# A change to a kernel

A Trainium2 kernel in Tile for eight cores. Each change is traced through the code before it is run; then its result is given, and at the end why.

## The inputs

From the reference program:

~~~python
D_MODEL = 1024
BATCH = 1
SEQ = 1024
DEPTH = 1
HEAD_DIM = 64
D_MIX = D_MODEL
GM_GROUPS = 4
GM_WIDTH = GM_GROUPS * HEAD_DIM
GM_CHUNK = 128
NSA_HEADS = 8
NSA_KV_HEADS = 2
NSA_WIDTH = NSA_HEADS * HEAD_DIM
NSA_KV_WIDTH = NSA_KV_HEADS * HEAD_DIM
CMP_BLOCK = 32
CMP_STRIDE = 16
CMP_HIDDEN = 2 * HEAD_DIM
SLC_BLOCK = 64
N_SLC = 16
WINDOW = 512
Q_BLOCK = 128
N_BRANCH = 3
HG_HEADS = 4
HG_WIDTH = HG_HEADS * HEAD_DIM
HG_CHUNK = 64
N_GROUPS = 4
EXPERTS_PER_GROUP = 4
N_EXPERTS = N_GROUPS * EXPERTS_PER_GROUP
TOP_K = 2
D_EXPERT = 512
IN_SPLITS = (GM_WIDTH, GM_WIDTH, NSA_WIDTH) + (NSA_KV_WIDTH,) * 6 + (N_BRANCH * NSA_HEADS,) + (HG_WIDTH,) * 4
IN_COLS = 2 * GM_WIDTH + NSA_WIDTH + 6 * NSA_KV_WIDTH + N_BRANCH * NSA_HEADS + 4 * HG_WIDTH
DEEPNORM_ALPHA = (2.0 * DEPTH) ** 0.25
DEEPNORM_BETA = (8.0 * DEPTH) ** -0.25
LN_EPS = 1e-5
RMS_EPS = 1e-6
NEG_INF = -1e30
FORCE_SELECT = 1e4
kernel_name = 'hybrid_gmlp_nsa_hgrn2_hmoe_deepnorm'
~~~

The reference program's inputs, by name, type and shape, before any split over the cores:

~~~text
x: bfloat16 [1, 1024, 1024]
w_in: bfloat16 [1, 1024, 2840]
gm_v_gain: bfloat16 [1, 256]
gm_v_bias: bfloat16 [1, 256]
gm_w_s: bfloat16 [1, 4, 128, 128]
gm_b_s: bfloat16 [1, 4, 128]
cmp_pos: bfloat16 [1, 2, 32, 64]
cmp_w1: bfloat16 [1, 2, 2048, 128]
cmp_w2: bfloat16 [1, 2, 128, 64]
nsa_gate_b: bfloat16 [1, 24]
hg_lower: bfloat16 [1, 256]
out_gain: bfloat16 [1, 1024]
w_out: bfloat16 [1, 1024, 1024]
ln1_g: bfloat16 [1, 1024]
ln1_b: bfloat16 [1, 1024]
router_group_w: bfloat16 [1, 1024, 4]
router_group_b: bfloat16 [1, 4]
router_expert_w: bfloat16 [1, 1024, 16]
router_expert_b: bfloat16 [1, 16]
exp_w_gate: bfloat16 [1, 16, 1024, 512]
exp_w_up: bfloat16 [1, 16, 1024, 512]
exp_w_down: bfloat16 [1, 16, 512, 1024]
ln2_g: bfloat16 [1, 1024]
ln2_b: bfloat16 [1, 1024]
~~~

## The kernel

This version passes the check below. Parts that the changes do not touch are left out, as marked.

~~~python
import numpy as np
import ml_dtypes
from concourse import mybir, bass
BF = mybir.dt.bfloat16
F32 = mybir.dt.float32
AF = mybir.ActivationFunctionType
OP = mybir.AluOpType
AX = mybir.AxisListType
G8 = [list(range(8))]
NEG = -1e30
ALPHA = 2.0 ** 0.25
LEVELS = (128, 64, 32, 16, 8, 4, 2)
C_ID, C_PT = 0, 128
C_FL, C_EO = 640, 656
C_CQ, C_CK, C_WQ, C_WK, C_TR, C_CMQ = [672 + 128 * i for i in range(6)]
C_HM = 1440
C_CMK = C_HM + 1024
C_IO = C_CMK + 1024
C_TS, C_ON, C_PR, C_R32, C_T11 = C_IO + 256, C_IO + 384, C_IO + 512, C_IO + 536, C_IO + 568
C_END = C_T11 + 11
Q0, K0, W0, X0, VS0, VW0, G0, SW = 0, 128, 256, 384, 512, 577, 642, 648
NT, NT0 = 11, 8
def _consts():
# ... lines 24 to 49 left out
    t[65, C_PT + W0:C_PT + W0 + 128] = 1
    t[66, C_PT + 384:C_PT + 512] = 1
    t[:, C_FL:C_FL + 8] = 1
    t[:64, C_EO] = 1
    t[64:, C_EO + 1] = 1
    t[:, C_R32:C_R32 + 32] = np.where(np.arange(32) % 8 == 0, 0, 1)[None, :]
    t[:, C_T11:C_T11 + 11] = 128 * np.arange(11)[None, :]
    return t.astype(ml_dtypes.bfloat16)
def input_shard_spec():
    return {}
def kernel(tc, ins, outs):
    nc = tc.nc
    out = outs[0]
    V, A, P, T, S = nc.vector, nc.scalar, nc.gpsimd, nc.tensor, nc.sync
    pid = nc.partition_id()
    grp = pid // 2
    par = pid % 2
    ctab = nc.inline_tensor(_consts(), name="ctab")
    w_in = ins["w_in"][0]
    from contextlib import ExitStack
    es = ExitStack()
    with es:
        const = es.enter_context(tc.sbuf_pool(name="const", bufs=1))
        es1 = ExitStack()
        ph1 = es1.enter_context(tc.sbuf_pool(name="ph1", bufs=1))
        wk = es1.enter_context(tc.sbuf_pool(name="wk", bufs=2))
        psw = es1.enter_context(tc.psum_pool(name="psw", bufs=5))
        pss = es1.enter_context(tc.psum_pool(name="pss", bufs=3))
        def bank():
            return psw.tile([128, 512], F32, name="bank", tag="bank")
        def big():
            return psb.tile([128, 1024], F32, name="big", tag="big")
        def small(shape=(128, 512), dt=F32):
            return pss.tile(list(shape), dt, name="small", tag="small")
        ct = const.tile([128, C_END], BF, name="ct")
        xown = const.tile([128, 1024], BF, name="xown")
        wbig = const.tile([128, 24576], BF, name="wbig")
        chunks = []
        o_ = 0
        for c0, c1 in ((512, 1024), (1024, 1408), (1408, 1816), (1816, 2328), (2328, 2840), (0, 512)):
            chunks.append((c0, c1, wbig[:, o_:o_ + 8 * (c1 - c0)].rearrange("p (k c) -> p k c", k=8)))
            o_ += 8 * (c1 - c0)
        def win(k, a, b):
            for c0, c1, v in chunks:
                if c0 <= a and b <= c1:
                    return v[:, k, a - c0:b - c0]
            raise ValueError((a, b))
        ident = ct[:, C_ID:C_ID + 128]
        def wload(c0, c1, eng=S):
            v = [v for a, b, v in chunks if (a, b) == (c0, c1)][0]
            eng.dma_start(out=v, in_=w_in[:, c0:c1].rearrange("(k p) c -> p k c", p=128))
        S.dma_start(out=xown[:], in_=ins["x"][0][bass.ds(pid * 128, 128), :])
        A.dma_start(out=ct[:, 0:C_CQ], in_=ctab[:, 0:C_CQ])
        wload(512, 1024)
        wload(1024, 1408)
        wload(1408, 1816)
        pos = ph1.tile([32, 128], BF, name="pos")
        S.dma_start(out=pos[:].rearrange("l (w d) -> l w d", w=2), in_=ins["cmp_pos"][0].rearrange("w l d -> l w d"))
        w2 = ph1.tile([128, 2, 64], BF, name="w2")
        S.dma_start(out=w2[:], in_=ins["cmp_w2"][0].rearrange("w h d -> h w d"))
        gb = ph1.tile([128, 3], BF, name="gb")
        S.dma_start(out=gb[:], in_=ins["nsa_gate_b"][0:1, bass.ds(pid * 3, 3)].broadcast_to([128, 3]))
        w1 = ph1.tile([128, 32, 128], BF, name="w1")
# ... lines 113 to 115 left out
        ws = ph1.tile([128, 4, 128], BF, name="ws")
        bs = ph1.tile([128, 4], BF, name="bs")
        gvg = ph1.tile([128, 256], BF, name="gvg")
        gvb = ph1.tile([128, 256], BF, name="gvb")
        gain = ph1.tile([128, 5], BF, name="gain")
        og = ins["out_gain"]
        xTo = ph1.tile([128, 1024], BF, name="xTo")
        ps = small((128, 1024), BF)
        for k in range(8):
            T.transpose(ps[:, k * 128:(k + 1) * 128], xown[:, k * 128:(k + 1) * 128], ident)
        V.tensor_copy(xTo[:], ps[:])
        xt = lambda k: xTo[:, k * 128:(k + 1) * 128]
        snd = ph1.tile([128, 8, SW], BF, name="snd")
        P.tensor_copy(snd[64:128, :, 0:384], ct[64:128, C_PT:C_PT + 384].unsqueeze(1).broadcast_to([64, 8, 384]))
# ... lines 130 to 132 left out
        half = const.tile([128, 32], F32, name="half")
        P.memset(half[:], -0.5)
        kca = ph1.tile([128, 128], BF, name="kca")
        P.memset(kca[0:64, :], 0.0)
        P.tensor_copy(kca[64:128, :], ct[64:128, C_PT + 384:C_PT + 512])
        hh = ph1.tile([128, 2, 64], BF, name="hh")
        P.memset(hh[:], 0.0)
        vca = ph1.tile([128, 65], BF, name="vca")
        P.memset(vca[:], 0.0)
        P.memset(vca[:, 64:65], 1.0)
        rst = ph1.tile([128, 256], F32, name="rst")
        P.memset(rst[:], 1.0)
        P.memset(rst[:].rearrange("p (j t) -> p j t", j=2)[:, :, 0:1], 0.0)
        def rep(ap, n=4):
            return ap.unsqueeze(1).broadcast_to([ap.shape[0], n, ap.shape[1]])
        def a_proj1():
            ps = small()
            for j in range(4):
                for k in range(8):
                    T.matmul(ps[:, j * 128:(j + 1) * 128], lhsT=win(k, 512 + j * 128, 640 + j * 128), rhs=xt(k), start=(k == 0), stop=(k == 7))
            p3 = ps[:].rearrange("p (j t) -> p j t", j=4)
            A.activation(snd[0:64, 0::2, Q0:Q0 + 128], p3[0:64], AF.Copy, scale=0.125)
            V.tensor_scalar(snd[0:64, 1::2, Q0:Q0 + 128], p3[64:128], 0.125, None, OP.mult)
        def a_proj2():
            ps = small()
            for k in range(8):
                T.matmul(ps[:, 256:384], lhsT=win(k, 1280, 1408), rhs=xt(k), start=(k == 0), stop=(k == 7))
# ... lines 160 to 168 left out
        def a_proj3():
            ps = small()
            for k in range(8):
                T.matmul(ps[:, 0:128], lhsT=xt(k), rhs=win(k, 1408, 1536), start=(k == 0), stop=(k == 7))
            for k in range(8):
                T.matmul(ps[:, 128:280], lhsT=xt(k), rhs=win(k, 1664, 1816), start=(k == 0), stop=(k == 7))
            ps2 = small()
            for k in range(8):
                T.matmul(ps2[:, 0:128], lhsT=win(k, 1536, 1664), rhs=xt(k), start=(k == 0), stop=(k == 7))
# ... lines 178 to 180 left out
            V.tensor_copy(snd[:, :, G0:G0 + 3], ps[:, 256:280].rearrange("p (h b) -> p h b", b=3))
            V.tensor_copy(snd[0:64, 0:4, W0:W0 + 128], rep(ps2[0:64, 0:128]))
            A.copy(snd[0:64, 4:8, W0:W0 + 128], rep(ps2[64:128, 0:128]))
        def norm_stats(src, n, eps):
            sq = wk.tile([128, 4, 64], F32, name="sq")
            P.tensor_tensor(sq[:, 0:n], src, src, OP.mult)
            ss = wk.tile([128, 8], F32, name="ss")
            V.tensor_reduce(ss[:, 0:n], sq[:, 0:n], AX.X, OP.add)
            V.tensor_scalar(ss[:, 0:n], ss[:, 0:n], 1.0 / 64, eps, OP.mult, OP.add)
            P.tensor_tensor(ss[:, 0:n], ss[:, 0:n], half[:, 0:n], OP.pow)
            return ss[:, 0:n]
        def bc(ap, n):
            return ap.unsqueeze(2).broadcast_to([128, n, 64])
        q2 = ph1.tile([128, 256], BF, name="q2")
        ff = ph1.tile([128, 256], F32, name="ff")
        hio = ph1.tile([128, 2, 4, 64], BF, name="hio")
        k2 = ph1.tile([128, 256], BF, name="k2")
        bn = ph1.tile([128, 256], F32, name="bn")
        ybl = ph1.tile([128, 2, 4, 64], BF, name="ybl")
        gx = ph1.tile([128, 2, 4, 64], BF, name="gx")
        vpid = nc.vector.partition_id()
        flag = ph1.tile([128, 1], F32, name="flag")
        V.tensor_copy(flag[:], ct[:, bass.ds(vpid % 2 + C_EO, 1)])
        cfl = ph1.tile([128, 8], F32, name="cfl")
        V.tensor_copy(cfl[:], ct[:, bass.ds(C_FL + 8 - vpid, 8)])
        def hg_proj():
            ps = small()
            for j in range(4):
                for k in range(8):
                    T.matmul(ps[:, j * 128:(j + 1) * 128], lhsT=win(k, 1816 + j * 128, 1944 + j * 128), rhs=xt(k), start=(k == 0), stop=(k == 7))
            A.copy(q2[:], ps[:, 0:256])
            V.tensor_copy(ff[:], ps[:, 256:512])
            ps = small()
            for k in range(8):
                T.matmul(ps[:], lhsT=xt(k), rhs=win(k, 2328, 2840), start=(k == 0), stop=(k == 7))
            A.copy(hio[:].rearrange("p a h d -> p (a h d)"), ps[:])
        gxf = ph1.tile([128, 512], F32, name="gxf")
        gxt = ph1.tile([128, 512], F32, name="gxt")
        def gm_a():
            ps = small()
            for k in range(8):
                T.matmul(ps[:], lhsT=xt(k), rhs=win(k, 0, 512), start=(k == 0), stop=(k == 7))
            A.copy(gxf[:], ps[:])
            P.tensor_tensor(gxt[:], gxf[:], gxf[:], OP.mult)
        def gm_b():
            V.tensor_scalar(gxt[:], gxt[:], 0.044715, 1.0, OP.mult, OP.add)
            P.tensor_tensor(gxt[:], gxt[:], gxf[:], OP.mult)
        def gm_c():
            A.activation(gxt[:], gxt[:], AF.Tanh, scale=0.7978845608028654)
            A.mul(gxf[:], gxf[:], 0.5)
        def gm_d():
            V.tensor_copy(gx[0:1, 0, 0, 0:1], kca[0:1, 0:1])
            V.scalar_tensor_tensor(gx[:].rearrange("p a h d -> p (a h d)"), gxt[:], 1.0, gxf[:], OP.add, OP.mult)
            V.tensor_reduce(mu[:], gx[:, 1], AX.X, OP.add)
            V.tensor_scalar(mu[:], mu[:], 1.0 / 64, None, OP.mult)
            P.tensor_tensor(gc[:], gx[:, 1], bc(mu[:], 4), OP.subtract)
        mu = ph1.tile([128, 4], F32, name="mu")
        gc = ph1.tile([128, 4, 64], F32, name="gc")
        gvn = ph1.tile([128, 4, 64], BF, name="gvn")
        yg = ph1.tile([128, 4, 64], F32, name="yg")
        def hg_decay():
            sp = wk.tile([128, 256], F32, name="sp", bufs=1)
            A.activation(sp[:], ff[:], AF.Softplus, scale=-1.0)
            V.tensor_tensor_scan(bn[:], rst[:], sp[:], 0.0, OP.mult, OP.add)
            P.tensor_tensor(sp[:], ff[:], sp[:], OP.add)
            A.activation(k2[:], sp[:], AF.Exp, scale=-1.0)
        wl = [ph1.tile([128, 256], BF, name=f"W{l}") for l in range(7)]
        def hg_level(l):
            B = LEVELS[l]
            nb, h = 256 // B, B // 2
            v3 = lambda ap: ap.rearrange("p (n b) -> p n b", b=B)
            b3 = v3(bn[:, 0:256])
            ref = b3[:, :, h - 1:h].broadcast_to([128, nb, h])
            D3 = v3(wk.tile([128, 256], F32, name="hD")[:])
            P.tensor_tensor(D3[:, :, 0:h], b3[:, :, 0:h], ref, OP.subtract)
            V.tensor_tensor(D3[:, :, h:], ref, b3[:, :, h:], OP.subtract)
            E3 = v3(wk.tile([128, 256], BF, name="hE")[:])
            A.activation(E3, D3, AF.Exp)
            W3 = v3(wl[l][:])
            P.tensor_tensor(W3[:, :, 0:h], E3[:, :, 0:h], v3(k2[:, 0:256])[:, :, 0:h], OP.mult)
            V.tensor_tensor(W3[:, :, h:], E3[:, :, h:], v3(q2[:])[:, :, h:], OP.mult)
        Eq = ph1.tile([128, 256], BF, name="Eq")
        us = ph1.tile([128, 130], F32, name="us")
        b4 = bn[:].rearrange("p (j t) -> p j t", j=2)
        def hg_state_prep():
            Dk = wk.tile([128, 256], F32, name="hD")
            V.tensor_tensor(Dk[:].rearrange("p (j t) -> p j t", j=2), b4, b4[:, :, 127:128].broadcast_to([128, 2, 128]), OP.subtract)
            Ek = wk.tile([128, 256], BF, name="hE")
            A.activation(Ek[:], Dk[:], AF.Exp)
            kd = wk.tile([128, 256], BF, name="kd", bufs=1)
            V.tensor_tensor(kd[:], Ek[:], k2[:], OP.mult)
            A.activation(us[:, 128:130].unsqueeze(2), b4[:, :, 127:128], AF.Exp, scale=-1.0)
            pk = small((128, 1024), BF)
            for j in range(2):
                T.transpose(pk[:, j * 128:(j + 1) * 128], kd[:, j * 128:(j + 1) * 128], ident)
            kdT = wk.tile([128, 256], BF, name="kdT", bufs=1)
            V.tensor_copy(kdT[:], pk[:, 0:256])
            pu = small()
            for h in range(4):
                p_, q_ = h // 2, h % 2
                T.matmul(pu[q_ * 64:q_ * 64 + 64, p_ * 64:p_ * 64 + 64], lhsT=kdT[:, p_ * 128 + q_ * 64:p_ * 128 + q_ * 64 + 64], rhs=hio[:, 0, h, :], start=True, stop=True)
            V.tensor_copy(us[:, 0:128], pu[:, 0:128])
            A.activation(Eq[:], bn[:, 0:256], AF.Exp, scale=-1.0)
            P.tensor_tensor(Eq[:], Eq[:], q2[:], OP.mult)
        hm = ct[:, C_HM:C_HM + 1024]
        yh = ph1.tile([128, 4, 64], F32, name="yh")
        def hg_chunk(h):
            jj, qd = h // 2, h % 2
            r = slice(qd * 64, qd * 64 + 64)
            js = slice(jj * 128, (jj + 1) * 128)
            am = wk.tile([128, 1024], BF, name="am")
            for u in range(2):
                pa = bank()
                for l in range(4 * u, 4 * u + 4):
                    a_, b_ = (wl[l], wl[l]) if l < 7 else (k2, q2)
                    T.matmul(pa[:, (l % 4) * 128:(l % 4 + 1) * 128], lhsT=a_[r, js], rhs=b_[r, js], start=True, stop=True)
                V.tensor_tensor(am[:, u * 512:(u + 1) * 512], pa[:], hm[:, u * 512:(u + 1) * 512], OP.mult)
            po = small()
            for l in range(8):
                T.matmul(po[:, 0:64], lhsT=am[:, l * 128:(l + 1) * 128], rhs=hio[:, 0, h, :], start=(l == 0), stop=(l == 7))
            A.copy(yh[:, h, :], po[:, 0:64])
        a_proj1()
        a_proj2()
        a_proj3()
        posT = ph1.tile([128, 32], BF, name="posT")
        ps = small((128, 1024), BF)
        T.transpose(ps[:, 0:32], pos[:, :], ident[0:32, 0:32])
        V.tensor_copy(posT[:], ps[:, 0:32])
        pbs = ph1.tile([128, 2], F32, name="pbs")
        for w in range(2):
            r = slice(w * 64, (w + 1) * 64)
            pb = small()
            for l in range(32):
                T.matmul(pb[:, 0:1], lhsT=w1[r, l, :], rhs=posT[r, l:l + 1], start=(l == 0), stop=(l == 31))
            V.tensor_copy(pbs[:, w:w + 1], pb[:, 0:1])
        rcva = ph1.tile([128, 8, SW], BF, name="rcva")
        with tc.collective(replica_groups=G8, shared_outs=[rcva[:]], sems=1) as cc_:
            (sem,) = cc_.sems
            inc = cc_.remote_dma_broadcast_einops(rcva[:].bitcast(F32), snd[:].bitcast(F32), remote_sem=sem, rearrange="R p S f -> S p R f")
            cc_.wait_inc(sem, inc, acquire=[rcva[:]])
        def gate(dst, src):
            P.tensor_copy(dst, src)
        r0 = rcva[0:1, 0, X0:X0 + 1]
        sl = snd[0:1, 0, G0:G0 + 1]
# ... lines 325 to 345 left out
        uga = ph1.tile([128, 8, 130], F32, name="uga")
        def u_gather():
            with tc.collective(replica_groups=G8, shared_outs=[uga[:]], sems=1) as cc_:
                (sem,) = cc_.sems
                inc = cc_.remote_dma_broadcast_einops(uga[:], us[:], remote_sem=sem, repeat="R p f -> S p R f")
                cc_.wait_inc(sem, inc, acquire=[uga[:]])
        xg = nc.dram_tensor("xg", [1024, 1024], BF)
        sc = nc.dram_tensor("sc", [1024, 1024], BF)
        zt = const.tile([128, 1024], BF, name="zt")
        P.memset(zt[:], 0.0)
        wo = const.tile([128, 8, 1024], BF, name="wo")
        lnp = const.tile([128, 4, 1024], BF, name="lnp")
        rw = const.tile([128, 8, 20], BF, name="rw")
        rb = const.tile([128, 20], BF, name="rb")
        ewgu = wbig[:, 0:16384].rearrange("p (e k c) -> p e k c", e=4, k=8)
        ewd = wbig[:, 16384:24576].rearrange("p (e m c) -> p e m c", e=4, m=2)
        def late_loads():
            for d_ in (wo[0:1, 0, 0:1], lnp[0:1, 0, 0:1], lnp[0:1, 1, 0:1], lnp[0:1, 2, 0:1], lnp[0:1, 3, 0:1], rw[0:1, 0, 0:1], rw[0:1, 0, 4:5]):
                gate(d_, r0)
            S.dma_start(out=wo[:], in_=ins["w_out"][0].rearrange("(k p) d -> p k d", p=128))
            for i, n in enumerate(("ln1_g", "ln1_b", "ln2_g", "ln2_b")):
                S.dma_start(out=lnp[:, i, :], in_=ins[n][0:1, :].broadcast_to([128, 1024]))
            with nc.allow_non_contiguous_dma(reason="router"):
                S.dma_start(out=rw[:, :, 0:4], in_=ins["router_group_w"][0].rearrange("(k p) c -> p k c", p=128))
                S.dma_start(out=rw[:, :, 4:20], in_=ins["router_expert_w"][0].rearrange("(k p) c -> p k c", p=128))
            S.dma_start(out=rb[:, 0:4], in_=ins["router_group_b"][0:1, :].broadcast_to([128, 4]))
            S.dma_start(out=rb[:, 4:20], in_=ins["router_expert_b"][0:1, :].broadcast_to([128, 16]))
        def zero_sc():
            S.dma_start(out=sc[:].rearrange("(t p) d -> p t d", p=128), in_=zt[:].unsqueeze(1).broadcast_to([128, 8, 1024]))
        def expert_loads():
            for g in range(4):
                for d_ in (ewgu[0:1, g, 0, 0:1], ewgu[0:1, g, 0, 256:257], ewd[0:1, g, 0, 0:1]):
                    gate(d_, r0)
                ex_ = bass.ds(grp + 4 * g, 1)
                hc = bass.ds(par * 256, 256)
                S.dma_start(out=ewgu[:, g, :, 0:256], in_=ins["exp_w_gate"][0][ex_, :, hc].rearrange("e (k p) c -> p (e k) c", p=128))
                S.dma_start(out=ewgu[:, g, :, 256:512], in_=ins["exp_w_up"][0][ex_, :, hc].rearrange("e (k p) c -> p (e k) c", p=128))
                S.dma_start(out=ewd[:, g], in_=ins["exp_w_down"][0][ex_, hc, :].rearrange("e (k p) c -> p (e k) c", p=128))
        late_loads()
        sb = ph1.tile([128, 2, 64], BF, name="sb")
        dm = ph1.tile([128, 8, 2], F32, name="dm")
        om = ph1.tile([128, 8], F32, name="om")
        um = ph1.tile([128, 7, 2, 64], F32, name="um")
        def st_a():
            cb = cfl[:].unsqueeze(2)
            P.tensor_tensor(um[:].rearrange("p c j v -> p c (j v)"), uga[:, 0:7, 0:128], cfl[:, 0:7].unsqueeze(2).broadcast_to([128, 7, 128]), OP.mult)
            V.tensor_scalar(om[:], cfl[:], -1.0, 1.0, OP.mult, OP.add)
            V.tensor_tensor(dm[:], uga[:, :, 128:130], cb.broadcast_to([128, 8, 2]), OP.mult)
            V.tensor_tensor(dm[:], dm[:], om[:].unsqueeze(2).broadcast_to([128, 8, 2]), OP.add)
        def st_b(cs):
            for c in cs:
                for j in range(2):
                    V.scalar_tensor_tensor(um[:, c, j, :], um[:, c - 1, j, :], dm[:, c, j:j + 1], um[:, c, j, :], OP.mult, OP.add)
        def st_c():
            V.tensor_copy(sb[:], um[:, 6])
        ccx = ph1.tile([128, 1024], BF, name="ccx")
        V.tensor_copy(ccx[:].rearrange("p (r t) -> p r t", r=8), rcva[:, :, X0:X0 + 128])
        gt = ph1.tile([128, 8, 3], F32, name="gt")
        V.tensor_tensor(gt[:], rcva[:, :, G0:G0 + 3], gb[:].unsqueeze(1).broadcast_to([128, 8, 3]), OP.add)
        def gelu(dst, x, tmp):
            V.scalar_tensor_tensor(tmp, x, 0.044715, x, OP.mult, OP.mult)
            V.scalar_tensor_tensor(tmp, tmp, 1.0, x, OP.add, OP.mult)
            A.activation(tmp, tmp, AF.Tanh, scale=0.7978845608028654)
            V.scalar_tensor_tensor(dst, tmp, 1.0, x, OP.add, OP.mult)
        def compress(w):
            r = slice(w * 64, (w + 1) * 64)
            ph = small()
            for l in range(32):
                T.matmul(ph[:, 0:63], lhsT=w1[r, l, :], rhs=ccx[r, l:l + 62 * 16 + 1:16], start=(l == 0), stop=(l == 31))
            cx = wk.tile([128, 2, 64], F32, name="cx")
            V.tensor_scalar(cx[:, 0, 0:63], ph[:, 0:63], pbs[:, w:w + 1], None, OP.add)
            gelu(hh[:, w, 0:63], cx[:, 0, 0:63], cx[:, 1, 0:63])
            pc = small()
            if w == 0:
                T.matmul(pc[0:64, 0:63], lhsT=w2[:, 0, :], rhs=hh[:, 0, 0:63], start=True, stop=True)
                V.tensor_scalar(kca[0:64, 0:63], pc[0:64, 0:63], 0.5, None, OP.mult)
            else:
                T.matmul(pc[0:63, 64:128], lhsT=hh[:, 1, 0:63], rhs=w2[:, 1, :], start=True, stop=True)
                V.tensor_scalar(vca[0:63, 0:64], pc[0:63, 64:128], 0.5, None, OP.mult)
        compress(0)
        A.activation(gt[:], gt[:], AF.Tanh, scale=0.5)
        V.tensor_scalar(gt[:], gt[:], 0.5, 0.5, OP.mult, OP.add)
        rv = ph1.tile([128, 1], F32, name="rv")
        P.memset(rv[:], 1.0)
        P.affine_select(out=rv[:], in_=rv[:], pattern=[[0, 1]], compare_op=OP.is_ge, fill=0.0, base=-31, channel_multiplier=1)
        V.tensor_tensor(gt[:, 0, 0:1], gt[:, 0, 0:1], rv[:], OP.mult)
        yT = const.tile([128, 4, 128], BF, name="yT")
        gainf = ph1.tile([128, 5], F32, name="gainf")
        def loc_T(a):
            pt = small((128, 1024), BF)
            for k in range(2):
                T.transpose(pt[:, k * 128:(k + 1) * 128], ybl[:, a].rearrange("p h d -> p (h d)")[:, k * 128:(k + 1) * 128], ident)
            for k in range(2):
                V.tensor_scalar(yT[:, 2 * a + k, :], pt[:, k * 128:(k + 1) * 128], gainf[:, 2 * a + k:2 * a + k + 1], None, OP.mult)
        ssb = ph1.tile([128, 3, 4], F32, name="ssb")
        sqb = ph1.tile([128, 3, 4, 64], F32, name="sqb")
        th = ph1.tile([128, 4, 64], F32, name="th")
        def sq_(i, src):
            P.tensor_tensor(sqb[:, i], src, src, OP.mult)
        def ms_(i, eps):
            V.tensor_reduce(ssb[:, i], sqb[:, i], AX.X, OP.add)
            V.tensor_scalar(ssb[:, i], ssb[:, i], 1.0 / 64, eps, OP.mult, OP.add)
            P.tensor_tensor(ssb[:, i], ssb[:, i], half[:, 0:4], OP.pow)
        def ho_a():
            for q_ in range(2):
                r = slice(q_ * 64, q_ * 64 + 64)
                pi = small()
                for j in range(2):
                    T.matmul(pi[:, j * 64:(j + 1) * 64], lhsT=Eq[r, j * 128:(j + 1) * 128], rhs=sb[r, j, :], start=True, stop=True)
                V.tensor_tensor(yh[:, q_::2, :], yh[:, q_::2, :], pi[:, 0:128].rearrange("p (j d) -> p j d", j=2), OP.add)
            sq_(0, yh[:])
        def ho_b():
            A.activation(th[:], hio[:, 1], AF.Tanh, scale=0.5)
            V.scalar_tensor_tensor(th[:], th[:], 1.0, hio[:, 1], OP.add, OP.mult)
        def ho_c():
            V.tensor_scalar(ssb[:, 0], ssb[:, 0], 0.5, None, OP.mult)
            V.tensor_tensor(yh[:], yh[:], bc(ssb[:, 0], 4), OP.mult)
            V.tensor_tensor(ybl[:, 1], yh[:], th[:], OP.mult)
        wsT = ph1.tile([128, 4, 128], BF, name="wsT")
        def gm_w():
            pw = small((128, 1024), BF)
            for g in range(4):
                T.transpose(pw[:, g * 128:(g + 1) * 128], ws[:, g, :], ident)
            V.tensor_tensor(wsT[:], pw[:, 0:512].rearrange("p (g t) -> p g t", g=4), ct[:, C_TR:C_TR + 128].unsqueeze(1).broadcast_to([128, 4, 128]), OP.mult)
        def gm_e():
            V.tensor_tensor(gvn[:], gc[:], bc(ssb[:, 1], 4), OP.mult)
            P.tensor_tensor(gvn[:], gvn[:], gvg[:].rearrange("p (g d) -> p g d", g=4), OP.mult)
            P.tensor_tensor(gvn[:], gvn[:], gvb[:].rearrange("p (g d) -> p g d", g=4), OP.add)
        def gm_f():
            pz = small()
            for g in range(4):
                T.matmul(pz[:, g * 64:(g + 1) * 64], lhsT=wsT[:, g, :], rhs=gvn[:, g, :], start=True, stop=True)
            V.tensor_tensor(yg[:], pz[:, 0:256].rearrange("p (g d) -> p g d", g=4), bs[:].unsqueeze(2).broadcast_to([128, 4, 64]), OP.add)
            P.tensor_tensor(yg[:], yg[:], gx[:, 0], OP.mult)
        def gm_g():
            V.tensor_tensor(ybl[:, 0], yg[:], bc(ssb[:, 2], 4), OP.mult)
        ycat = ph1.tile([128, 8, 65], F32, name="ycat")
        P.memset(ycat[:, :, 64:65], 8e-3)
        ybf = ph1.tile([128, 8, 128], BF, name="ybf")
        sq8 = ph1.tile([128, 8], F32, name="sq8")
        q_ = lambda c: rcva[:, c, Q0:Q0 + 128]
        kk = lambda o, a, b: rcva[:, a:b, o:o + 128]
        n3 = lambda ap: ap.rearrange("p (n k) -> p n k", k=128)
        def s_piece(blocks, c):
            ps = bank()
            i = 0
            while i < len(blocks):
                o, k, m = blocks[i]
                n = 1
                if m is None:
                    while i + n < len(blocks) and blocks[i + n] == (o, k + n, None):
                        n += 1
                d_ = ps[:, i * 128:(i + n) * 128]
                T.matmul(n3(d_), lhsT=q_(c), rhs=kk(o, k, k + n), start=True, stop=(m is None))
                if m is not None:
                    T.matmul(d_, lhsT=ident, rhs=ct[:, m:m + 128], start=False, stop=True)
                i += n
            return ps
        def att_max(c):
            lo = max(0, c - 4)
            slc = [(K0, k, None if k < c else C_CQ) for k in range(c + 1)]
            wn = [(W0, k, C_CQ if k == c else (C_WQ if c >= 4 and k == lo else None)) for k in range(lo, c + 1)]
            mx = wk.tile([128, 2, 2], F32, name="mx")
            mb = wk.tile([128, 3], BF, name="mb")
            for b_, bl in enumerate((slc, wn)):
                for i in range(0, len(bl), 4):
                    pcs = bl[i:i + 4]
                    ps = s_piece(pcs, c)
                    V.tensor_reduce(mx[:, i // 4, b_:b_ + 1] if c >= 4 else mb[:, b_:b_ + 1], ps[:, 0:len(pcs) * 128], AX.X, OP.max)
            ps = bank()
            T.matmul(ps[:, 0:63], lhsT=q_(c), rhs=kca[:, 0:63], start=True, stop=False)
            T.matmul(ps[:, 0:63], lhsT=ident, rhs=ct[:, C_CMQ + 56 - 8 * c:C_CMQ + 56 - 8 * c + 63], start=False, stop=True)
            V.tensor_reduce(mb[:, 2:3], ps[:, 0:63], AX.X, OP.max)
            if c >= 4:
                V.tensor_tensor(mb[:, 0:2], mx[:, 0, :], mx[:, 1, :], OP.max)
            pm = small()
            T.matmul(pm[64:67, 0:128], lhsT=mb[:], rhs=ident, start=True, stop=True)
            A.mul(rcva[64:67, c, Q0:Q0 + 128], pm[64:67, 0:128], -1.0)
        def att_exp(c):
            lo = max(0, c - 4)
            p1 = wk.tile([128, 1024], BF, name="p1")
            p2 = wk.tile([128, 768], BF, name="p2")
            slc = [(rcva[:, k, K0:K0 + 128], C_CK if k == c else None) for k in range(c + 1)]
            wn = [(kca[:], C_CMK + c * 128)] + [(rcva[:, k, W0:W0 + 128], C_CK if k == c else (C_WK if c >= 4 and k == lo else None)) for k in range(lo, c + 1)]
            for pp, bl in ((p1, slc), (p2, wn)):
                for i in range(0, len(bl), 4):
                    pcs = bl[i:i + 4]
                    ps = bank()
                    for n, (ap, m) in enumerate(pcs):
                        d_ = ps[:, n * 128:(n + 1) * 128]
                        T.matmul(d_, lhsT=ap, rhs=q_(c), start=True, stop=(m is None))
                        if m is not None:
                            T.matmul(d_, lhsT=ident, rhs=ct[:, m:m + 128], start=False, stop=True)
                    A.activation(pp[:, i * 128:(i + len(pcs)) * 128], ps[:, 0:len(pcs) * 128], AF.Exp)
            return p1, p2
        def att_out(c, p1, p2):
            lo = max(0, c - 4)
            nk = c - lo
            o = small()
            T.matmul(o[:, 0:65], lhsT=p2[:, 0:128], rhs=vca[:], start=True, stop=True)
            for k in range(c + 1):
                T.matmul(o[:, 65:130], lhsT=p1[:, k * 128:(k + 1) * 128], rhs=rcva[:, k, VS0:VS0 + 65], start=(k == 0), stop=(k == c))
            for i in range(nk + 1):
                T.matmul(o[:, 130:195], lhsT=p2[:, (i + 1) * 128:(i + 2) * 128], rhs=rcva[:, lo + i, VW0:VW0 + 65], start=(i == 0), stop=(i == nk))
            o3 = o[:, 0:195].rearrange("p (b d) -> p b d", b=3)
            cf = wk.tile([128, 3], F32, name="cf")
            V.reciprocal(cf[:].unsqueeze(2), o3[:, :, 64:65])
            V.tensor_tensor(cf[:], cf[:], gt[:, c, :], OP.mult)
            A.activation(ycat[:, c, 0:64], o3[:, 0, 0:64], AF.Copy, scale=cf[:, 0:1])
            V.scalar_tensor_tensor(ycat[:, c, 0:64], o3[:, 1, 0:64], cf[:, 1:2], ycat[:, c, 0:64], OP.mult, OP.add)
            V.scalar_tensor_tensor(ycat[:, c, 0:64], o3[:, 2, 0:64], cf[:, 2:3], ycat[:, c, 0:64], OP.mult, OP.add)
            jk = wk.tile([128, 65], F32, name="jk")
            A.activation(jk[:], ycat[:, c, :], AF.Square, scale=0.125, accum_out=sq8[:, c:c + 1])
        def att_rs(c):
            P.tensor_tensor(sq8[:, c:c + 1], sq8[:, c:c + 1], half[:, 0:1], OP.pow)
        def att_fin(c):
            V.tensor_scalar(ybf[:, c, :].rearrange("p (a d) -> p a d", a=2), ycat[:, c, 0:64].unsqueeze(1).broadcast_to([128, 2, 64]), sq8[:, c:c + 1], None, OP.mult)
        snd2 = ph1.tile([128, 8, 128], BF, name="snd2")
        rcv = const.tile([128, 8, 128], BF, name="rcv")
        gfl = ph1.tile([128, 1], F32, name="gfl")
        def att_T(cs):
            pt = small((128, 1024), BF)
            for c in cs:
                T.transpose(pt[:, c * 128:(c + 1) * 128], ybf[:, c, :], ident)
            c0, c1 = min(cs), max(cs) + 1
            V.tensor_scalar(snd2[:, c0:c1, :], pt[:, c0 * 128:c1 * 128].rearrange("p (s t) -> p s t", t=128), gfl[:], None, OP.mult)
        att_max(7)
        att_max(6)
        compress(1)
        order = [7, 6, 5, 4, 3, 2, 1, 0]
        def gains():
            V.tensor_copy(gainf[:], gain[:])
            V.tensor_tensor(gfl[:], gainf[:, 4:5], flag[:], OP.mult)
        side = [hg_proj, hg_decay, hg_state_prep, u_gather] + [lambda l=l: hg_level(l) for l in range(7)] + [lambda: hg_chunk(0), lambda: hg_chunk(1), gm_a, expert_loads, lambda: hg_chunk(2), gm_b, lambda: hg_chunk(3), gm_c,
                gains, st_a, gm_d, gm_w, lambda: st_b((1, 2, 3)), lambda: sq_(1, gc[:]), lambda: st_b((4, 5, 6)), st_c, lambda: ms_(1, 1e-5), ho_a, gm_e,
                lambda: ms_(0, 1e-6), ho_b, gm_f, ho_c, lambda: sq_(2, yg[:]), lambda: loc_T(1), lambda: ms_(2, 1e-6), gm_g, lambda: loc_T(0)]
        def step(n=2):
            for _ in range(n):
                if side:
                    side.pop(0)()
        pend = None
        outs_ = []
        for n, c in enumerate(order):
            pp_ = att_exp(c)
            step()
            if n + 2 < 8:
                att_max(order[n + 2])
            step()
            if pend is not None:
                att_out(*pend)
                outs_.append(pend[0])
            if len(outs_) > 1:
                att_rs(outs_[-2])
            step()
            if len(outs_) > 2:
                att_fin(outs_[-3])
            if n == 6:
                att_T((7, 6, 5, 4))
            pend = (c, *pp_)
        att_out(*pend)
        att_rs(1)
        att_rs(0)
        step(len(side))
        for c in (2, 1, 0):
            att_fin(c)
        att_T((3, 2, 1, 0))
        py = [bank(), bank()]
        for n in range(2):
            for j, k in enumerate((0, 1, 6, 7)):
                T.matmul(py[n][:], lhsT=yT[:, j, :], rhs=wo[:, k, n * 512:(n + 1) * 512], start=(j == 0), stop=False)
        with tc.collective(replica_groups=G8, shared_outs=[rcv[:]], sems=1) as cc_:
            (sem,) = cc_.sems
            inc = cc_.remote_dma_broadcast_einops(rcv[:], snd2[:], remote_sem=sem, rearrange="R p S f -> S p R f")
            cc_.wait_inc(sem, inc, acquire=[rcv[:]])
        rs2 = const.tile([128, 4, 128], BF, name="rs2")
        z1 = const.tile([128, 1024], F32, name="z1")
        st1 = const.tile([128, 2, 6], F32, name="st1")
        V.tensor_tensor(rs2[:], rcv[:, 0::2, :], rcv[:, 1::2, :], OP.add)
        for n in range(2):
            hs = slice(n * 512, (n + 1) * 512)
            for j in range(4):
                T.matmul(py[n][:], lhsT=rs2[:, j, :], rhs=wo[:, 2 + j, hs], start=False, stop=(j == 3))
            V.scalar_tensor_tensor(z1[:, hs], xown[:, hs], ALPHA, py[n][:], OP.mult, OP.add)
            V.bn_stats(st1[:, n, :], z1[:, hs])
        es1.close()
        psb = es.enter_context(tc.psum_pool(name="psb", bufs=3))
        pss = es.enter_context(tc.psum_pool(name="pss2", bufs=2))
        ph2 = es.enter_context(tc.sbuf_pool(name="ph2", bufs=1, reuse_waits="tile"))
        wk2 = es.enter_context(tc.sbuf_pool(name="wk2", bufs=2))
        def rstd(st):
            ag = ph2.tile([128, 2], F32, name=f"ag_{st.tensor.name}")
            V.bn_aggr(ag[:], st.rearrange("p a b -> p (a b)"))
            r_ = ph2.tile([128, 1], F32, name=f"r_{st.tensor.name}")
            V.tensor_scalar(r_[:], ag[:, 1:2], 1e-5, None, OP.add)
            P.tensor_tensor(r_[:], r_[:], half[:, 0:1], OP.pow)
            return ag[:, 0:1], r_[:]
        x1 = ph2.tile([128, 1024], F32, name="x1")
        m_, r_ = m1_, r1 = rstd(st1[:])
        x1b = ph2.tile([128, 1024], BF, name="x1b")
# ... lines 645 to 650 left out
        ga = ph2.tile([128, 8, 16], F32, name="ga")
        with tc.collective(replica_groups=G8, shared_outs=[xg[:], ga[:]], sems=2) as cc_:
            sem, sem2 = cc_.sems
            inc = cc_.remote_dma_broadcast_einops(xg[:], x1b[:], remote_sem=sem, repeat="R p f -> S (R p) f")
            pt2 = small((128, 1024), BF)
            for k in range(8):
                T.transpose(pt2[:, k * 128:(k + 1) * 128], x1b[:, k * 128:(k + 1) * 128], ident)
            x1T = ph2.tile([128, 1024], BF, name="x1T")
            V.tensor_copy(x1T[:], pt2[:])
            pl = small()
            for k in range(8):
                T.matmul(pl[:, 0:20], lhsT=x1T[:, k * 128:(k + 1) * 128], rhs=rw[:, k, :], start=(k == 0), stop=(k == 7))
            lg = ph2.tile([128, 20], F32, name="lg")
            V.tensor_tensor(lg[:], pl[:, 0:20], rb[:], OP.add)
            gm = ph2.tile([128, 8], F32, name="gm")
            oh = ph2.tile([128, 4], F32, name="oh")
            V.tensor_reduce(gm[:, 0:1], lg[:, 0:4], AX.X, OP.max)
            V.tensor_scalar(oh[:], lg[:, 0:4], gm[:, 0:1], None, OP.is_equal)
            ex = ph2.tile([128, 4], F32, name="ex")
# ... lines 670 to 672 left out
            t4 = ph2.tile([128, 4, 4], F32, name="t4")
            V.tensor_tensor(t4[:], lg[:, 4:20].rearrange("p (g j) -> p g j", g=4), oh[:].unsqueeze(2).broadcast_to([128, 4, 4]), OP.mult)
            le = ph2.tile([128, 4], F32, name="le")
            V.tensor_reduce(le[:], t4[:].rearrange("p g j -> p j g"), AX.X, OP.add)
            m1 = ph2.tile([128, 4], F32, name="m1")
            m2 = ph2.tile([128, 4], F32, name="m2")
            le2 = ph2.tile([128, 4], F32, name="le2")
# ... lines 680 to 692 left out
            gate = ph2.tile([128, 4, 4], F32, name="gate")
# ... lines 694 to 698 left out
        gsel = ph2.tile([128, 4, 8], F32, name="gsel")
        V.tensor_copy(gsel[:].unsqueeze(3), ga[:].rearrange("p r (g j) -> p g r j", j=4)[:, :, :, bass.ds(vgrp, 1)])
        sel = ph2.tile([128, 32], BF, name="sel")
        V.tensor_scalar(sel[:], gsel[:].rearrange("p g r -> p (g r)"), 0.0, None, OP.is_gt)
        pcn = small()
        T.matmul(pcn[:, 0:32], lhsT=ct[:, C_TS:C_TS + 128], rhs=sel[:], start=True, stop=True)
        T.matmul(pcn[:, 32:64], lhsT=ct[:, C_ON:C_ON + 128], rhs=sel[:], start=True, stop=True)
        vals = ph2.tile([128, 8, 5], BF, name="vals")
        P.tensor_copy(vals[:, :, 0:3], ct[:, C_PR:C_PR + 24].rearrange("p (r c) -> p r c", c=3))
        gtk = ph2.tile([128, 8], F32, name="gtk")
# ... lines 709 to 711 left out
        inc_ = ph2.tile([128, 32], F32, name="inc_")
        V.tensor_tensor_scan(inc_[:], ct[:, C_R32:C_R32 + 32], pcn[:, 32:64], 0.0, OP.mult, OP.add)
        cnt = inc_[:].rearrange("p (g r) -> p g r", r=8)[:, :, 7:8].rearrange("p g o -> p (g o)")
        t4b = ph2.tile([128, 4], mybir.dt.int32, name="t4b")
        V.tensor_scalar(t4b[:], cnt, 127.0, None, OP.add)
        V.tensor_scalar(t4b[:], t4b[:], 127, None, OP.bitwise_and)
        w4 = ph2.tile([128, 4], F32, name="w4")
        V.scalar_tensor_tensor(w4[:], cnt, 127.0, t4b[:], OP.add, OP.subtract)
        e4 = ph2.tile([128, 4], F32, name="e4")
        V.tensor_tensor_scan(e4[:], ct[:, C_ON:C_ON + 4], w4[:], 0.0, OP.mult, OP.add)
        b4_ = ph2.tile([128, 4], F32, name="b4_")
        V.tensor_tensor(b4_[:], e4[:], w4[:], OP.subtract)
        eid = ph2.tile([128, NT], mybir.dt.int32, name="eid")
        eif = ph2.tile([128, NT], F32, name="eif")
# ... lines 726 to 729 left out
        ntl = ph2.tile([128, 1], mybir.dt.int32, name="ntl")
        V.tensor_copy(ntl[:], e4[:, 3:4])
        pos_ = ph2.tile([128, 32], F32, name="pos_")
# ... lines 733 to 736 left out
        p8 = ph2.tile([128, 8], F32, name="p8")
        V.tensor_reduce(p8[:], pos_[:].rearrange("p (g r) -> p r g", r=8), AX.X, OP.add)
        lowi = ph2.tile([128, 8], mybir.dt.int32, name="lowi")
        low = ph2.tile([128, 8], F32, name="low")
# ... lines 741 to 744 left out
        toh = ph2.tile([128, 8, NT], BF, name="toh")
        V.tensor_tensor(toh[:], p8[:].unsqueeze(2).broadcast_to([128, 8, NT]), io11.unsqueeze(1).broadcast_to([128, 8, NT]), OP.is_equal)
        wv = ph2.tile([128, 8, 5, NT], BF, name="wv")
        V.tensor_tensor(wv[:], toh[:].unsqueeze(2).broadcast_to([128, 8, 5, NT]), vals[:].unsqueeze(3).broadcast_to([128, 8, 5, NT]), OP.mult)
        oneh = ph2.tile([128, 8, 128], BF, name="oneh")
        pix = small()
        for r in range(8):
            V.tensor_scalar(oneh[:, r, :], ct[:, C_IO:C_IO + 128], low[:, r:r + 1], None, OP.is_equal)
            T.matmul(pix[:, 0:5 * NT], lhsT=oneh[:, r, :], rhs=wv[:, r].rearrange("p v i -> p (v i)"), start=(r == 0), stop=(r == 7))
        vls = ph2.tile([128, 5, NT], F32, name="vls")
        V.tensor_copy(vls[:].rearrange("p a b -> p (a b)"), pix[:, 0:5 * NT])
        idg = ph2.tile([128, NT], mybir.dt.int32, name="idg")
        V.scalar_tensor_tensor(idg[:], vls[:, 1, :], 128.0, vls[:, 0, :], OP.mult, OP.add)
        V.tensor_scalar(vls[:, 2, :], vls[:, 2, :], -4096.0, 4096.0, OP.mult, OP.add)
        ids = ph2.tile([128, NT], mybir.dt.int32, name="ids")
        V.tensor_tensor(ids[:], vls[:, 2, :], idg[:], OP.add)
        gsl = ph2.tile([128, NT], F32, name="gsl")
        V.tensor_tensor(gsl[:], vls[:, 3, :], vls[:, 4, :], OP.add)
        V.tensor_scalar(gsl[:], gsl[:], 0.5, None, OP.mult)
        _, ev = nc.values_load_multi_w_load_instructions(eid[0:1, 0:NT], engines=[mybir.EngineType.PE], min_val=0, max_val=3)
        xs = ph2.tile([128, NT0, 1024], BF, name="xs")
        scat = []
        def m_gather(i):
            P.indirect_dma_start(out=xs[:, i % NT0, :], out_offset=None, in_=xg[:], in_offset=bass.IndirectOffsetOnAxis(ap=idg[:, i:i + 1], axis=0))
        def m_tr(i):
            pp = small((128, 1024), BF)
            for k in range(8):
                T.transpose(pp[:, k * 128:(k + 1) * 128], xs[:, i % NT0, k * 128:(k + 1) * 128], ident)
            xT = wk2.tile([128, 1024], BF, name="xT", bufs=3)
            V.tensor_copy(xT[:], pp[:])
            return xT
        def m_up(i, xT):
            pg = big()
            for k in range(8):
                T.matmul(pg[:, 0:512], lhsT=xT[:, k * 128:(k + 1) * 128], rhs=wbig[:, 0:16384].rearrange("p (e kc) -> p e kc", e=4)[:, bass.ds(ev[i], 1), k * 512:(k + 1) * 512].rearrange("p e c -> p (e c)"), start=(k == 0), stop=(k == 7))
            th_ = wk2.tile([128, 256], F32, name="th_")
            A.activation(th_[:], pg[:, 0:256], AF.Tanh, scale=0.5)
            V.scalar_tensor_tensor(th_[:], th_[:], 1.0, pg[:, 0:256], OP.add, OP.mult)
            hb = wk2.tile([128, 256], BF, name="hb")
            V.scalar_tensor_tensor(hb[:], pg[:, 256:512], gsl[:, i:i + 1], th_[:], OP.mult, OP.mult)
            return hb
        def m_down(i, hb):
            ph_ = small((128, 1024), BF)
            for m in range(2):
                T.transpose(ph_[:, m * 128:(m + 1) * 128], hb[:, m * 128:(m + 1) * 128], ident)
            hT = wk2.tile([128, 256], BF, name="hT")
# ... lines 791 to 796 left out
            ysl = wk2.tile([128, 1024], BF, name="ysl", bufs=3)
# ... lines 798 to 803 left out
        def m_tiles(ts):
# ... lines 805 to 812 left out
            for n_, i in enumerate(ts):
                if n_ + 1 < len(ts):
                    xTs[ts[n_ + 1]] = m_tr(ts[n_ + 1])
                hbs[i] = m_up(i, xTs.pop(i))
                if n_:
                    m_down(ts[n_ - 1], hbs.pop(ts[n_ - 1]))
            m_down(ts[-1], hbs.pop(ts[-1]))
        m_tiles(list(range(NT0)))
        nv = nc.values_load(ntl[0:1, 0:1], min_val=0, max_val=128 * NT)
        with tc.If(nv > 128 * NT0):
            scat.clear()
            m_tiles(list(range(NT0, NT)))
        for n in range(2):
            hs = slice(n * 512, (n + 1) * 512)
            V.scalar_tensor_tensor(x1[:, hs], z1[:, hs], r1, lnp[:, 1, hs], OP.mult, OP.add)
        yr = ph2.tile([128, 8, 1024], BF, name="yr")
# ... lines 829 to 833 left out
        z2 = ph2.tile([128, 1024], F32, name="z2")
        st2 = ph2.tile([128, 2, 6], F32, name="st2")
# ... lines 836 to 842 left out
        yfin = ph2.tile([128, 1024], BF, name="yfin")
# ... lines 844 to 856 left out
~~~

## The check

Each version is built for the chip and then run in the instruction-level simulator with its race detector on. The run must end, and the outputs must be finite and agree with the reference within bounds. A version can fail by a data race, a semaphore race, a deadlock, NaN or inf, wrong values, a read of memory that it has not written, or a refusal by the build. The simulator fills memory that was never written with NaN and refuses most reads of bytes that still belong to an earlier tile. Tile gives a tile its slot at its first write; tiles of one tag take their slots in the order in which the code first writes them, while other ready work may be reordered; a deadlock over slots is found when the kernel is built.

## Change 1, to the kernel above

~~~diff
--- before.py
+++ after.py
@@ -73,8 +73,11 @@
         es1 = ExitStack()
         ph1 = es1.enter_context(tc.sbuf_pool(name="ph1", bufs=1))
         wk = es1.enter_context(tc.sbuf_pool(name="wk", bufs=2))
-        psw = es1.enter_context(tc.psum_pool(name="psw", bufs=5))
-        pss = es1.enter_context(tc.psum_pool(name="pss", bufs=3))
+        psw = es1.enter_context(tc.psum_pool(name="psw", bufs=4))
+        pss = es1.enter_context(tc.psum_pool(name="pss", bufs=2))
+        psf = es1.enter_context(tc.psum_pool(name="psf", bufs=2))
+        def fill(shape=(128, 512), dt=F32):
+            return psf.tile(list(shape), dt, name="fill", tag="fill")
         def bank():
             return psw.tile([128, 512], F32, name="bank", tag="bank")
         def big():
@@ -204,20 +207,20 @@
         cfl = ph1.tile([128, 8], F32, name="cfl")
         V.tensor_copy(cfl[:], ct[:, bass.ds(C_FL + 8 - vpid, 8)])
         def hg_proj():
-            ps = small()
+            ps = fill()
             for j in range(4):
                 for k in range(8):
                     T.matmul(ps[:, j * 128:(j + 1) * 128], lhsT=win(k, 1816 + j * 128, 1944 + j * 128), rhs=xt(k), start=(k == 0), stop=(k == 7))
             A.copy(q2[:], ps[:, 0:256])
             V.tensor_copy(ff[:], ps[:, 256:512])
-            ps = small()
+            ps = fill()
             for k in range(8):
                 T.matmul(ps[:], lhsT=xt(k), rhs=win(k, 2328, 2840), start=(k == 0), stop=(k == 7))
             A.copy(hio[:].rearrange("p a h d -> p (a h d)"), ps[:])
         gxf = ph1.tile([128, 512], F32, name="gxf")
         gxt = ph1.tile([128, 512], F32, name="gxt")
         def gm_a():
-            ps = small()
+            ps = fill()
             for k in range(8):
                 T.matmul(ps[:], lhsT=xt(k), rhs=win(k, 0, 512), start=(k == 0), stop=(k == 7))
             A.copy(gxf[:], ps[:])
@@ -270,12 +273,12 @@
             kd = wk.tile([128, 256], BF, name="kd", bufs=1)
             V.tensor_tensor(kd[:], Ek[:], k2[:], OP.mult)
             A.activation(us[:, 128:130].unsqueeze(2), b4[:, :, 127:128], AF.Exp, scale=-1.0)
-            pk = small((128, 1024), BF)
+            pk = fill((128, 1024), BF)
             for j in range(2):
                 T.transpose(pk[:, j * 128:(j + 1) * 128], kd[:, j * 128:(j + 1) * 128], ident)
             kdT = wk.tile([128, 256], BF, name="kdT", bufs=1)
             V.tensor_copy(kdT[:], pk[:, 0:256])
-            pu = small()
+            pu = fill()
             for h in range(4):
                 p_, q_ = h // 2, h % 2
                 T.matmul(pu[q_ * 64:q_ * 64 + 64, p_ * 64:p_ * 64 + 64], lhsT=kdT[:, p_ * 128 + q_ * 64:p_ * 128 + q_ * 64 + 64], rhs=hio[:, 0, h, :], start=True, stop=True)
@@ -290,12 +293,12 @@
             js = slice(jj * 128, (jj + 1) * 128)
             am = wk.tile([128, 1024], BF, name="am")
             for u in range(2):
-                pa = bank()
+                pa = fill()
                 for l in range(4 * u, 4 * u + 4):
                     a_, b_ = (wl[l], wl[l]) if l < 7 else (k2, q2)
                     T.matmul(pa[:, (l % 4) * 128:(l % 4 + 1) * 128], lhsT=a_[r, js], rhs=b_[r, js], start=True, stop=True)
                 V.tensor_tensor(am[:, u * 512:(u + 1) * 512], pa[:], hm[:, u * 512:(u + 1) * 512], OP.mult)
-            po = small()
+            po = fill()
             for l in range(8):
                 T.matmul(po[:, 0:64], lhsT=am[:, l * 128:(l + 1) * 128], rhs=hio[:, 0, h, :], start=(l == 0), stop=(l == 7))
             A.copy(yh[:, h, :], po[:, 0:64])
@@ -432,7 +435,7 @@
         yT = const.tile([128, 4, 128], BF, name="yT")
         gainf = ph1.tile([128, 5], F32, name="gainf")
         def loc_T(a):
-            pt = small((128, 1024), BF)
+            pt = fill((128, 1024), BF)
             for k in range(2):
                 T.transpose(pt[:, k * 128:(k + 1) * 128], ybl[:, a].rearrange("p h d -> p (h d)")[:, k * 128:(k + 1) * 128], ident)
             for k in range(2):
@@ -449,7 +452,7 @@
         def ho_a():
             for q_ in range(2):
                 r = slice(q_ * 64, q_ * 64 + 64)
-                pi = small()
+                pi = fill()
                 for j in range(2):
                     T.matmul(pi[:, j * 64:(j + 1) * 64], lhsT=Eq[r, j * 128:(j + 1) * 128], rhs=sb[r, j, :], start=True, stop=True)
                 V.tensor_tensor(yh[:, q_::2, :], yh[:, q_::2, :], pi[:, 0:128].rearrange("p (j d) -> p j d", j=2), OP.add)
@@ -463,7 +466,7 @@
             V.tensor_tensor(ybl[:, 1], yh[:], th[:], OP.mult)
         wsT = ph1.tile([128, 4, 128], BF, name="wsT")
         def gm_w():
-            pw = small((128, 1024), BF)
+            pw = fill((128, 1024), BF)
             for g in range(4):
                 T.transpose(pw[:, g * 128:(g + 1) * 128], ws[:, g, :], ident)
             V.tensor_tensor(wsT[:], pw[:, 0:512].rearrange("p (g t) -> p g t", g=4), ct[:, C_TR:C_TR + 128].unsqueeze(1).broadcast_to([128, 4, 128]), OP.mult)
@@ -472,7 +475,7 @@
             P.tensor_tensor(gvn[:], gvn[:], gvg[:].rearrange("p (g d) -> p g d", g=4), OP.mult)
             P.tensor_tensor(gvn[:], gvn[:], gvb[:].rearrange("p (g d) -> p g d", g=4), OP.add)
         def gm_f():
-            pz = small()
+            pz = fill()
             for g in range(4):
                 T.matmul(pz[:, g * 64:(g + 1) * 64], lhsT=wsT[:, g, :], rhs=gvn[:, g, :], start=True, stop=True)
             V.tensor_tensor(yg[:], pz[:, 0:256].rearrange("p (g d) -> p g d", g=4), bs[:].unsqueeze(2).broadcast_to([128, 4, 64]), OP.add)
@@ -571,7 +574,6 @@
             V.tensor_scalar(snd2[:, c0:c1, :], pt[:, c0 * 128:c1 * 128].rearrange("p (s t) -> p s t", t=128), gfl[:], None, OP.mult)
         att_max(7)
         att_max(6)
-        compress(1)
         order = [7, 6, 5, 4, 3, 2, 1, 0]
         def gains():
             V.tensor_copy(gainf[:], gain[:])
@@ -579,24 +581,19 @@
         side = [hg_proj, hg_decay, hg_state_prep, u_gather] + [lambda l=l: hg_level(l) for l in range(7)] + [lambda: hg_chunk(0), lambda: hg_chunk(1), gm_a, expert_loads, lambda: hg_chunk(2), gm_b, lambda: hg_chunk(3), gm_c,
                 gains, st_a, gm_d, gm_w, lambda: st_b((1, 2, 3)), lambda: sq_(1, gc[:]), lambda: st_b((4, 5, 6)), st_c, lambda: ms_(1, 1e-5), ho_a, gm_e,
                 lambda: ms_(0, 1e-6), ho_b, gm_f, ho_c, lambda: sq_(2, yg[:]), lambda: loc_T(1), lambda: ms_(2, 1e-6), gm_g, lambda: loc_T(0)]
-        def step(n=2):
-            for _ in range(n):
-                if side:
-                    side.pop(0)()
         pend = None
         outs_ = []
         for n, c in enumerate(order):
             pp_ = att_exp(c)
-            step()
             if n + 2 < 8:
                 att_max(order[n + 2])
-            step()
+            if n == 1:
+                compress(1)
             if pend is not None:
                 att_out(*pend)
                 outs_.append(pend[0])
             if len(outs_) > 1:
                 att_rs(outs_[-2])
-            step()
             if len(outs_) > 2:
                 att_fin(outs_[-3])
             if n == 6:
@@ -605,10 +602,11 @@
         att_out(*pend)
         att_rs(1)
         att_rs(0)
-        step(len(side))
         for c in (2, 1, 0):
             att_fin(c)
         att_T((3, 2, 1, 0))
+        for f_ in side:
+            f_()
         py = [bank(), bank()]
         for n in range(2):
             for j, k in enumerate((0, 1, 6, 7)):
~~~

### Trace

1. The hunks, in order.
   - Pools: `psw` 5→4 bufs, `pss` 3→2, new `psf` with 2 bufs, tag "fill", and a helper `fill`.
   - `hg_proj`, `gm_a`, `hg_state_prep`, `hg_chunk`, `loc_T`, `ho_a`, `gm_w`, `gm_f`: PSUM tiles move from `small()` or `bank()` to `fill()`. Shapes and indices are unchanged.
   - The early `compress(1)` is removed. It comes back at `if n == 1:`, ahead of that trip's `att_out`.
   - `step` and its three calls per trip are removed, as is `step(len(side))`.
   - `for f_ in side: f_()` is added after `att_T((3, 2, 1, 0))` and before `py`.

2. Banks. A `[128, 512]` F32 tile is 2 KiB per partition, and so is a `(128, 1024)` BF tile. That makes one bank each, and 4 + 2 + 2 = 8 banks. The Trainium skill's PSUM page gives 8 banks of 2 KiB per partition, so the pools fit exactly. The `psb` and `pss2` pools open only after `es1.close()`.

3. Do two `pss` slots suffice? `a_proj3` holds `ps` and `ps2` together, which is two. Some of its lines (178 to 180) are left out, but the printed readers `V.tensor_copy(snd[:, :, G0:G0 + 3], ps[...])` and `A.copy(..., rep(ps2[64:128, 0:128]))` follow both. `compress` takes `ph`, reads it into `cx`, then takes `pc`. `att_out` takes only `o`, `att_max` only `pm`, and `att_T` only `pt`. No printed function needs a third live tile.

4. Do two `psf` slots suffice? `hg_proj` drains its first `ps` by `A.copy(q2[:], ...)` and `V.tensor_copy(ff[:], ...)`; its second goes to `hio`. In `hg_state_prep`, `pk` ends at `kdT` before `pu` is needed. In `hg_chunk`, `pa` for u = 0 ends at its `am` multiply, and u = 1 takes the other slot. `po` waits for one `pa` to be read, and that read does not depend on `po`. There is no cycle.

5. Do four `psw` slots suffice? `s_piece` returns one bank that is reduced at once, and `att_exp` uses one per group of up to four blocks, each ended by `A.activation(pp[...])`. `py` takes two and keeps them until `z1`, after every side function. `hg_chunk` no longer asks this pool for anything, and no `bank()` call follows `py`, so nothing waits behind `py`.

6. Does the moved `compress(1)` still precede its readers? It writes `vca[0:63, 0:64]`, whose only printed reader is `att_out`, at `rhs=vca[:]`. At n = 0, `pend` is None and no `att_out` runs. At n = 1 the code runs `att_exp(6)`, `att_max(5)`, `compress(1)` and then `att_out(7, ...)`. The write therefore precedes the first read. Its inputs `ccx`, `pbs`, `w1`, `w2` and `hh` were all set up earlier. `kca`, which the scores use, comes from `compress(0)`, which has not moved.

7. Which values made in `side` are wanted by the attention loop? Each function there needs its outputs compared with the loop's reads.
   - `hg_*`, `st_*` and `ho_*` write `q2`, `ff`, `hio`, `bn`, `k2`, `wl`, `us`, `uga`, `um`, `sb`, `yh`, `th`, `ybl`. The loop reads none of these.
   - `gm_*` write `gxf`, `gxt`, `gx`, `gc`, `gvn`, `yg`, `wsT`. The loop reads none of these.
   - `loc_T` writes `yT`, read by the `py` matmuls after the side loop.
   - `gains` writes `gainf` and `gfl`. The loop's `att_T` has `V.tensor_scalar(snd2[:, c0:c1, :], ..., gfl[:], None, OP.mult)`, which reads `gfl`.

8. Following `gfl`. It is created as `gfl = ph1.tile([128, 1], F32, name="gfl")`, just before `att_T`. Its one printed writer is `V.tensor_tensor(gfl[:], gainf[:, 4:5], flag[:], OP.mult)` inside `gains`. The code from the creation of `gfl` through both `att_T` calls is printed in full, so no left-out line can write it in between.

9. Before the change, positions in `side` run: 0 to 3 the first four functions, 4 to 10 the levels, 11 and 12 two chunks, 13 `gm_a`, 14 `expert_loads`, 15 chunk 2, 16 `gm_b`, 17 chunk 3, 18 `gm_c`, 19 `gains`. Each trip popped 3 × 2 = 6 entries, so index 19 was popped in trip n = 3 (entries 18 to 23). `att_T((7, 6, 5, 4))` runs at n = 6, three trips later.

10. After the change, trips n = 0 to 7 pop nothing.
    - At n = 2, `att_out(6)` ends and `att_rs(7)` runs.
    - At n = 6, `outs_` holds 7, 6, 5, 4, 3, 2, so `att_fin(4)` has just run and `ybf` is ready for 7, 6, 5 and 4.
    - `att_T((7, 6, 5, 4))` then transposes them and multiplies by `gfl[:]`, which no instruction has yet written.
    - `att_T((3, 2, 1, 0))` reads it a second time.
    - Only then does `for f_ in side` reach `gains`.

11. Could the scheduler put `gains` first all the same? Dependencies are traced from the order of the code: the reads in `att_T` come first and the write in `gains` follows them, so the write is ordered after the reads. `gfl` has `bufs=1` and its own tag, and a tile gets its slot at its first write, so at the read there is not even a slot with data. The operand is a `[P, 1]` scalar read per partition. No path supplies it.

12. Remaining places. `gainf` is written by `gains` before both `loc_T` calls inside `side`, so that tile is sound. `expert_loads` overwrites `wbig` only after `hg_proj` and `gm_a` have been traced, at positions 0 and 13 against 14. `us` is written before `u_gather`. `gate` is rebound to a tile only much later in the code, after `expert_loads` has been called. `step` has no remaining caller.

13. Weighing. The bank budget, the slot counts and the moved `compress(1)` all close. One fault remains and it holds on every schedule: both `att_T` calls use `gfl` before its only writer. It is met while the read is placed or executed, before NaN could travel through `snd2` and the exchange to an output. The forecast is a read of memory that was never written, with NaN as the less likely form in which it is reported.

Verdict before the run: it reads memory that it has not written, or goes out of bounds (chance of passing: 3 in 100).

### Result

The version read memory that it had not written, or went out of bounds.

~~~text
concourse.bass_interp.WorkerFailure: Worker process crashed during simulation: 1 (exit code 1), 2 (exit code 1), 3 (exit code 1), 4 (exit code 1), 5 (exit code 1), 6 (exit code 1), 7 (exit code 1), 8 (exit code 1)
Worker 1 raised RuntimeError: Attempt to read data for sbuf tensor gfl_502 (id: 78) accessed memory that's uninitialized
(The other workers' errors are in this exception's `raised`, and on stderr.)
~~~

## Trying a fix

Steps 8 and 10 found this fault: `gfl_502` is the tile `gfl`, read by `att_T` at n = 6 while its only writer `gains` waits in `side`. All eight workers crashed; only the text of worker 1 is shown. Tracing `gains()` before the loop supplies the value to both `att_T` calls.

~~~diff
--- before.py
+++ after.py
@@ -579,6 +579,7 @@
             V.tensor_copy(gainf[:], gain[:])
             V.tensor_tensor(gfl[:], gainf[:, 4:5], flag[:], OP.mult)
+        gains()
         side = [hg_proj, hg_decay, hg_state_prep, u_gather] + [lambda l=l: hg_level(l) for l in range(7)] + [lambda: hg_chunk(0), lambda: hg_chunk(1), gm_a, expert_loads, lambda: hg_chunk(2), gm_b, lambda: hg_chunk(3), gm_c,
-                gains, st_a, gm_d, gm_w, lambda: st_b((1, 2, 3)), lambda: sq_(1, gc[:]), lambda: st_b((4, 5, 6)), st_c, lambda: ms_(1, 1e-5), ho_a, gm_e,
+                st_a, gm_d, gm_w, lambda: st_b((1, 2, 3)), lambda: sq_(1, gc[:]), lambda: st_b((4, 5, 6)), st_c, lambda: ms_(1, 1e-5), ho_a, gm_e,
                 lambda: ms_(0, 1e-6), ho_b, gm_f, ho_c, lambda: sq_(2, yg[:]), lambda: loc_T(1), lambda: ms_(2, 1e-6), gm_g, lambda: loc_T(0)]
         pend = None
~~~

`gainf` and `gfl` are now written before either `att_T`, and `loc_T` still finds `gainf`. The inputs `gain` and `flag` are ready: no function in `side` writes them, and `gain` is likely loaded in the left-out lines before the loop. No tile is added, so the PSUM count stays at 8 banks. What remains is a second fault behind the first, in the side work now traced after the loop; its slots and its order of reads appear sound. Chance of passing: 88 in 100.

The patched version passed the check.

The run confirms that the early `gains()` satisfies both `att_T` reads and that no second fault was behind them in this check; the patched version was not run on a chip. The patch cures the fault. It gives up only the deferral of `gains`; the pools, the moved `compress(1)` and the other side work stay. That `gain` is loaded before the loop was a guess at left-out lines.

## Why change 1 failed

A value must be written in the code before its reader, because Tile takes the order of write and read from the code. That rule comes from how Tile tracks dependencies, and the simulator's check enforces it here, because `gfl` had never been written. Before the change the pops in each trip kept it, by running `gains` three trips ahead of the first read. What a chip would do at that read is not shown here; by the code, the product would go into `snd2` and from there to all cores (not run).

The trace in hindsight. The forecast was right. Steps 7, 8 and 10 decided it. Step 9's index recounts: 4 + 7 entries, then eight more through `gm_c`, put `gains` at 19, and trip 3 takes 18 to 23. Step 10's list of six finished blocks at n = 6 also recounts. One detail is false: in step 6, the call at n = 1 is `att_max(order[3])`, that is `att_max(4)`; `att_max(5)` ran at n = 0. `compress(1)` still stands ahead of `att_out(7, ...)`, so that step's conclusion holds. Step 7's lists are also short: among others they leave out `Eq`, `dm`, `om`, `mu`, `sqb` and `ssb`, none of which the loop reads. The result settles step 13's doubt between a refused read and NaN. The patched version, which keeps the new pools and the moved `compress(1)`, supports the conclusions of steps 2 to 6 in the simulator. Step 3 leaned on unseen lines of `a_proj3`, as it said.

To carry over. When a list of deferred functions is moved behind a loop, list every tile those functions write and check each against every read that now stands ahead of them, in the loop and between the loop and their new place, small scale factors such as `gfl` included.
